# A change to a kernel

A Trainium2 kernel in Tile for eight cores. Each change is traced through the code before it is run; then its result is given, and at the end why.

## The inputs

From the reference program:

~~~python
D_MODEL = 1024
BATCH = 1
SEQ = 512
DEPTH = 1
CHUNK = 64
NORM_EPS = 1e-6
GDN_HEADS = 4
GDN_DK = 64
GDN_DV = 64
GDN_CONV = 4
DIFF_HEADS = 4
DIFF_DV = 64
DIFF_DQK = DIFF_DV // 2
Q_BLOCK = 128
SGU_GROUPS = 4
SGU_DG = 64
SGU_LEN = 128
SWA_HEADS = 4
SWA_KV_HEADS = 2
SWA_DH = 64
WINDOW = 128
WIN_CHUNKS = WINDOW // CHUNK
N_EXPERTS = 16
N_EXPERT_GROUPS = 4
EXPERTS_PER_GROUP = N_EXPERTS // N_EXPERT_GROUPS
TOP_K = 2
D_EXPERT = 512
GDN_W = GDN_HEADS * GDN_DV
DIFF_W = DIFF_HEADS * DIFF_DV
SGU_W = SGU_GROUPS * SGU_DG
SWA_W = SWA_HEADS * SWA_DH
SWA_KV_W = SWA_KV_HEADS * SWA_DH
D_MIX = GDN_W + DIFF_W + SGU_W + SWA_W
GDN_QKV = 2 * GDN_HEADS * GDN_DK + GDN_W
DIFF_QK = DIFF_HEADS * 2 * DIFF_DQK
SPLIT_SIZES = (GDN_QKV, GDN_W, GDN_HEADS, GDN_HEADS, DIFF_QK, DIFF_QK, DIFF_W, 2 * SGU_W, SWA_W, SWA_KV_W, SWA_KV_W)
D_IN = sum(SPLIT_SIZES)
kernel_name = "hybrid_parallel_heads_moe_encoder"
~~~

The reference program's inputs, by name, type and shape, before any split over the cores:

~~~text
x: bfloat16 [1, 512, 1024]
c: bfloat16 [1, 1024]
norm1: bfloat16 [1, 1024]
norm2: bfloat16 [1, 1024]
w_ada: bfloat16 [1, 1024, 6144]
b_ada: bfloat16 [1, 6144]
w_in: bfloat16 [1, 1024, 2824]
b_in: bfloat16 [1, 2824]
w_out: bfloat16 [1, 1024, 1024]
b_out: bfloat16 [1, 1024]
conv_w: bfloat16 [1, 4, 768]
a_log: bfloat16 [1, 4]
dt_bias: bfloat16 [1, 4]
gdn_norm: bfloat16 [1, 64]
lam_q1: bfloat16 [1, 32]
lam_k1: bfloat16 [1, 32]
lam_q2: bfloat16 [1, 32]
lam_k2: bfloat16 [1, 32]
diff_norm: bfloat16 [1, 64]
sgu_norm: bfloat16 [1, 4, 64]
sgu_w: bfloat16 [1, 4, 128, 128]
sgu_b: bfloat16 [1, 4, 128]
sinks: bfloat16 [1, 4]
router_w: bfloat16 [1024, 16]
router_b: bfloat16 [16]
w_gate: bfloat16 [1, 16, 1024, 512]
w_up: bfloat16 [1, 16, 1024, 512]
w_down: bfloat16 [1, 16, 512, 1024]
final_norm: bfloat16 [1024]
~~~

## The kernel

This version passes the check below. Parts that the changes do not touch are left out, as marked.

~~~python
import numpy as np
import ml_dtypes
import concourse.bass as bass
import concourse.tile as tile
from concourse import mybir
F = mybir.dt.float32
B = mybir.dt.bfloat16
ALU = mybir.AluOpType
AF = mybir.ActivationFunctionType
AX = mybir.AxisListType
RG = [list(range(8))]
EPS = 1e-6
# ... lines 13 to 16 left out
def dbg(name, ap):
    if DBG is not None:
        DBG(name, ap)
# ... lines 20 to 35 left out
def _common_consts():
    i = np.arange(128)
    a, b = i[:, None], i[None, :]
    same = lambda n: (a // n) == (b // n)
    tabs = [
        a == b,
# ... lines 42 to 48 stand in the diff
        ((b // 16) % 2 == 0) & (a == a),
        ((b // 16) % 2 == 1) & (a == a),
# ... lines 51 to 69 left out
def kernel(tc, ins, outs):
    nc = tc.nc
    V, S, G, T, Q = nc.vector, nc.scalar, nc.gpsimd, nc.tensor, nc.sync
    preln = _preln(tc, nc)
# ... lines 74 to 79 left out
    par = rng(pid & 1, 1)
# ... lines 81 to 85 left out
    import contextlib
    with contextlib.ExitStack() as st:
        P0 = st.enter_context(tc.sbuf_pool(name="p0", bufs=1))
        stx = contextlib.ExitStack()
        PX = stx.enter_context(tc.sbuf_pool(name="px", bufs=1, side="right"))
# ... lines 91 to 106 stand in the diff
        wa = ins["w_ada"][0]
        Q.dma_start(out=wada[:, 0:2048], in_=wa[:, 0:2048])
        cb = t0([128, 10 * 128], B, "cb")
        S.dma_start(out=cb[:, 0:128], in_=ctab[:, 0:128])
        xt = PX.tile([128, 4, 1024], B, name="xt")
        xv = ins["x"][0].rearrange("(t p) d -> p t d", p=128)
        vec = t0([72, 128], B, "vec")
        G.dma_start(out=vec[0:48, :], in_=ins["b_ada"][0].rearrange("(r p) -> r p", p=128))
        G.dma_start(out=vec[48:56, :], in_=ins["norm1"][0].rearrange("(r p) -> r p", p=128))
        brow = t0([1, 2824], B, "brow")
        G.dma_start(out=brow[:], in_=ins["b_in"][0:1, :])
        cwr = t0([4, 768], B, "cwr")
        G.dma_start(out=cwr[:], in_=ins["conv_w"][0])
# ... lines 120 to 143 stand in the diff
        ones = t0([128, 128], F, "ones")
        V.memset(ones[:], 1.0)
        onesb = t0([1, 128], B, "onesb")
# ... lines 147 to 152 stand in the diff
        lamv = t0([128, 4, 32], B, "lamv")
        sgw = t0([128, 128], B, "sgw")
        sgb = t0([64, 128], B, "sgb")
        vn = t0([2, 128], B, "vn")
        V.memset(vn[:], 0.0)
        kt = t0([128, 768], F, "kt")
        xo = t0([64, 1024], B, "xo")
# ... lines 160 to 163 left out
        wout = t0([128, 4, 2, 1024], B, "wout")
# ... lines 165 to 185 left out
        def heavy_loads():
            wo = ins["w_out"][0].rearrange("(two par h p) c -> two p h par c", two=2, par=2, h=4)
            for two in range(2):
                for pp in range(2):
                    Q.dma_start(out=wout[two * 64:(two + 1) * 64, :, pp, :], in_=wo[two][:, :, pp, :])
            for e in range(2):
                Q.dma_start(out=wg[:, e], in_=ins["w_gate"][0, e].rearrange("(k p) f -> p k f", p=128))
                Q.dma_start(out=wu[:, e], in_=ins["w_up"][0, e].rearrange("(k p) f -> p k f", p=128))
            for e in range(2):
# ... lines 195 to 201 stand in the diff
            PS = st1.enter_context(tc.psum_pool(name="ps", bufs=1))
            def pw(shape=(128, 512), dt=F, name="w"):
                return PW.tile(list(shape), dt, name=name, tag="w")
            def t1(shape, dt, name):
                return P1.tile(shape, dt, name=name)
            small = PS.tile([128, 512], F, name="small")
            cs = t1([128, 1], F, "cs")
# ... lines 209 to 212 left out
            snd1 = t1([128, 32], F, "snd1")
            rec1 = t1([128, 8, 32], F, "rec1")
# ... lines 215 to 217 left out
            V.tensor_copy(snd1[:], pa[:, 0:32])
            with tc.collective(replica_groups=RG, shared_outs=[rec1[:]], sems=1) as cc:
# ... lines 220 to 228 stand in the diff
            V.tensor_copy(vecT[:, 0:56], vps[:, 0:56])
            vhT = t1([128, 12], F, "vhT")
            T.transpose(vps[:, 80:84], vh[:, 0:128], identb[0:4, 0:4])
            T.transpose(vps[0:64, 84:88], vh[:, 128:192], identb[0:4, 0:4])
            V.tensor_copy(vhT[:, 0:4], vps[:, 80:84])
            V.tensor_copy(vhT[0:64, 4:8], vps[0:64, 84:88])
            ssq = t1([128, 4], F, "ssq")
# ... lines 236 to 249 left out
            rbc = t1([128, 512], F, "rbc")
            V.tensor_copy(rbc[:], rps[:])
            xT = t1([128, 8, 512], B, "xT")
# ... lines 253 to 261 left out
            V.tensor_tensor(mod[:, 0:16], mod[:, 0:16], vecT[:, 0:16], ALU.add)
            A1 = t1([128, 8], F, "A1")
            V.scalar_tensor_tensor(A1[:], mod[:, 8:16], 1.0, vecT[:, 48:56], ALU.add, ALU.mult)
            s1 = t1([128, 8, 2], B, "s1")
            V.tensor_copy(s1[:, :, 0], mod[:, 0:8])
            V.tensor_tensor(s1[:, :, 1], mod[:, 0:8], s1[:, :, 0], ALU.subtract)
            gate = t1([1, 8], F, "gate")
# ... lines 269 to 304 stand in the diff
            for m in range(32):
                T.matmul(pa2[:, 2 * m:2 * m + 2], wada[:, 2048 + m * 128:2048 + (m + 1) * 128], chl[:], start=True, stop=True)
            V.tensor_copy(snd2[:], pa2[:, 0:64])
            with tc.collective(replica_groups=RG, shared_outs=[rec2[:]], sems=1) as cc:
                (rs,) = cc.sems
                inc = cc.remote_dma_broadcast_einops(rec2[:], snd2[:], remote_sem=rs, repeat="R p f -> S p R f")
                cc.wait_inc(rs, inc, acquire=[rec2[:]])
            vps2 = pw((128, 512), B, name="vps2")
            T.transpose(vps2[:, 0:72], vec[:], identb[0:72, 0:72])
            vecU = t0([128, 72], F, "vecU")
# ... lines 315 to 320 stand in the diff
                with tc.manual_schedule(engines={ACT}):
                    _even(tc, nc, locals())
            with cmp.Else():
                with tc.manual_schedule(engines={ACT}):
                    _odd(tc, nc, locals())
            V.tensor_reduce(mod[:, 16:48], rec2[:].rearrange("p r (m two) -> p m r two", two=2), AX.XY, ALU.add)
            V.tensor_tensor(mod[:, 16:48], mod[:, 16:48], vecU[:, 16:48], ALU.add)
        dbg("mod", mod[:])
# ... lines 329 to 348 stand in the diff
            for n in names.split():
# ... lines 350 to 493 stand in the diff
        bc2 = lambda ap: ap.unsqueeze(1).to_broadcast([128, 2, 128])
# ... lines 495 to 497 left out
        def mm2(lhsT, rhs, name):
            ps = [pw(name=f"{name}{g}") for g in GR]
            for g in GR:
                for i in range(2):
                    s_ = slice(i * 128, (i + 1) * 128)
                    T.matmul(ps[g][:, s_], lhsT[g][:, s_], rhs[g][:, s_], start=True, stop=True)
            return ps
        def tr2(src, name):
            ps = [pw(name=f"{name}{g}") for g in GR]
            for g in GR:
                for i in range(2):
                    s_ = slice(i * 128, (i + 1) * 128)
# ... lines 510 to 541 left out
        ET = mask(NTg, e64, "ET", G)
        b4 = mm2(BT2, B2, "b4")
# ... lines 544 to 549 stand in the diff
        Y3 = addp(mm2(B4, Y2, "y3"), Y2, "Y3")
        Y4 = addp(mm2(B8, Y3, "y4"), Y3, "Y4")
        Z = sb(mm2(E3, Y4, "zz"), "Z", 1)
        X4 = sb(tr2(Y4, "x4"), "X4", 1)
        Y5 = addp(mm2(X4, Z, "ww"), Y4, "Y5")
        Rg = [R[:, 2 * g:2 * g + 2, :].rearrange("p t c -> p (t c)") for g in GR]
# ... lines 556 to 561 left out
        for i in range(4):
            s_ = slice(i * 128, (i + 1) * 128)
            T.matmul(aw[0:64, s_], UWs(i, 0, 64), AT[:, s_], start=True, stop=True)
        for i in range(4):
            s_ = slice(i * 128, (i + 1) * 128)
            T.matmul(po[0:64, s_], UWs(i, 64, 128), AT[:, s_], start=(i == 0), stop=True, skip_group_check=True)
        Qe = t((64, 512), "Qe")
# ... lines 569 to 582 left out
        for n in range(1, 8):
            cs_ = slice(n * 64, (n + 1) * 64)
            T.matmul(po[0:64, cs_], St[n], Qe[:, cs_], start=False, stop=True, skip_group_check=True)
            if n < 7:
# ... lines 587 to 589 left out
                V.tensor_tensor(s_n[:], sp_[0:64, 0:64], Bn[:, n, :], ALU.add)
                St.append(s_n[:])
# ... lines 592 to 627 stand in the diff
        ls = t((128, 2), "ls")
        V.tensor_reduce(ls[:], lp[:], AX.X, ALU.add)
        S.activation(ls[:], ls[:], AF.Exp)
        nlam = t((128, 1), "nlam")
        V.tensor_tensor(nlam[:], ls[:, 1:2], ls[:, 0:1], ALU.subtract)
# ... lines 633 to 641 stand in the diff
            for m in range(2):
                ps = pw(name="sc")
                T.matmul(ps[:, 0:n], zq[32 * m:32 * m + 32, qs], zk[32 * m:32 * m + 32, 0:n], start=True, stop=True)
                s_ = POB.tile([128, 512], F, name=f"s{m}")
                V.scalar_tensor_tensor(s_[:, 0:n], ps[:, 0:n], 32 ** -0.5, kt[:, 512 - n:512], ALU.mult, ALU.add)
                nm = POB.tile([128, 1], F, name=f"nm{m}")
# ... lines 648 to 656 stand in the diff
            tp = pw(name="tpp")
            for j in range(i + 1):
# ... lines 659 to 666 stand in the diff
            T.matmul(ps[:, 0:n2], zq[64:128, qs], zk[64:128, k0:k0 + n2], start=True, stop=True)
            s_ = POB.tile([128, 256], F, name="sws")
            V.scalar_tensor_tensor(s_[:, 0:n2], ps[:, 0:n2], 0.125, kt[:, 768 - n2:768], ALU.mult, ALU.add)
            nm = POB.tile([128, 1], F, name="nmw")
            V.tensor_reduce(nm[:], s_[:, 0:n2], AX.X, ALU.max)
            V.tensor_scalar(nm[:], nm[:], snk[:], -1.0, ALU.max, ALU.mult)
# ... lines 673 to 678 stand in the diff
            tp = pw(name="tpw")
            for j in range(n2 // 128):
# ... lines 681 to 704 stand in the diff
    preln = _preln(tc, nc)
    om, mod, vecU, ident, identb, ones, epst, xo = (L[n] for n in ("om", "mod", "vecU", "ident", "identb", "ones", "epst", "xo"))
    wout, wg, wu, wd, rw, rb, dt_, fnr, pairM, ch0, ch1 = (L[n] for n in ("wout", "wg", "wu", "wd", "rw", "rb", "dt_", "fnr", "pairM", "ch0", "ch1"))
    out = L["out"]
    with contextlib.ExitStack() as st:
        P2 = st.enter_context(tc.sbuf_pool(name="p2", bufs=1))
        PW = st.enter_context(tc.psum_pool(name="pw2", bufs=7))
        PSm = st.enter_context(tc.psum_pool(name="psm2", bufs=1))
        def t(shape, name, dt=F):
# ... lines 714 to 723 stand in the diff
        for k in range(8):
            T.transpose(xp[:, k * 64:(k + 1) * 64], xo[:, k * 128:(k + 1) * 128], identb[0:64, 0:64])
# ... lines 726 to 728 left out
        bk = lambda ap: ap.unsqueeze(2).to_broadcast([128, 8, 64])
        k8 = lambda ap: ap.rearrange("p (k t) -> p k t", k=8)
        V.tensor_tensor(xb[:], k8(xp[:]), bk(gb[:]), ALU.add)
        A2 = t((128, 8), "A2")
# ... lines 733 to 741 stand in the diff
            ks = slice(4 * i, 4 * i + 4)
            V.tensor_copy(x1[:, ks, :], yv[:, :, 0, :])
            V.tensor_tensor(x1[:, ks, :], x1[:, ks, :], yv[:, :, 1, :], ALU.add)
        V.tensor_tensor(x1[:], x1[:], bk(g1), ALU.mult)
        V.tensor_tensor(x1[:], x1[:], xb[:], ALU.add)
        dbg("x1", x1[:])
# ... lines 748 to 765 left out
        with tc.collective(replica_groups=RG, shared_outs=[hT[:]], sems=1) as cc:
            (rs,) = cc.sems
            inc = cc.remote_dma_broadcast_einops(hT[:], hh[:].rearrange("p k t -> p (k t)"), remote_sem=rs, repeat="R p f -> S p R f")
            cc.wait_inc(rs, inc, acquire=[hT[:]])
# ... lines 770 to 779 left out
        sv = sel[:].rearrange("p (g a b) -> p g a b", g=4, a=2)
# ... lines 781 to 805 left out
        gt = t((64, 16), "gtx")
# ... lines 807 to 813 left out
        with tc.collective(replica_groups=RG, shared_outs=[ga[:]], sems=1) as cc:
            (rs,) = cc.sems
            inc = cc.remote_dma_broadcast_einops(ga[:], gt[:], remote_sem=rs, rearrange="R (j p) (S e) -> S (R p) j e", sizes=dict(j=4, p=16, S=8, e=2))
            cc.wait_inc(rs, inc, acquire=[ga[:]])
# ... lines 818 to 837 left out
        fn = t((128, 512), "fn")
# ... lines 839 to 869 left out
        with tc.collective(replica_groups=RG, shared_outs=[yr[:]], sems=1) as cc:
            (rs,) = cc.sems
            inc = cc.remote_dma_broadcast_einops(yr[:], ypt[:].rearrange("q j (ch c) -> q (j ch) c", ch=2), remote_sem=rs,
                                                 rearrange="R (S p) jc c -> S (jc p) R c", sizes=dict(S=8, p=16))
            cc.wait_inc(rs, inc, acquire=[yr[:]])
# ... lines 875 to 889 left out
        of = t((128, 512), "of", B)
        V.scalar_tensor_tensor(of[:], x2[:], fr[:], fn[:], ALU.mult, ALU.mult)
        oa = t((128, 8, 512), "oa", B)
        with tc.collective(replica_groups=RG, shared_outs=[oa[:]], sems=1) as cc:
            (rs,) = cc.sems
            inc = cc.remote_dma_broadcast_einops(oa[:], of[:], remote_sem=rs, repeat="R q c -> S q R c")
            cc.wait_inc(rs, inc, acquire=[oa[:]])
# ... lines 897 to 901 left out
~~~

## The check

Each version is built for the chip and then run in the instruction-level simulator with its race detector on. The run must end, and the outputs must be finite and agree with the reference within bounds. A version can fail by a data race, a semaphore race, a deadlock, NaN or inf, wrong values, a read of memory that it has not written, or a refusal by the build. The simulator fills memory that was never written with NaN and refuses most reads of bytes that still belong to an earlier tile. Tile gives a tile its slot at its first write; tiles of one tag take their slots in the order in which the code first writes them, while other ready work may be reordered; a deadlock over slots is found when the kernel is built. The race detector takes semaphore waits and drains, with what follows from them, as order. Queue order serves between TensorE's matmuls and transposes, except in the row-tile case below; on another engine it does not order a compute instruction's write after an earlier compute instruction's read, whatever the distance. It also counts as data races, when nothing orders them, two engines on one PSUM bank and 32-partition quadrant, reads included; two matmuls from different row tiles of one tiling mode into one bank and quadrant; and two Pool instructions in which different Q7 cores both read or both write the same 16 partitions, the cores being counted from each operand's start partition. A wait on an engine's compute instruction covers its earlier compute instructions. Most reads of SBUF or PSUM bytes last written under another tensor's name are refused, padding included.

## Change 1, to the kernel above

~~~diff
--- before.py
+++ after.py
@@ -42,7 +42,7 @@
         (a <= b) & same(64),
         same(64),
         (a < b) & same(64),
-        same(16),
+        same(16) & (a != b),
         same(32) & ~same(16),
         same(64) & ~same(32),
         (a // 32 == b // 32) & (a % 16 == b % 16),
@@ -91,16 +91,19 @@
         def t0(shape, dt, name):
             return P0.tile(shape, dt, name=name)
         h2 = rng(pid >> 2, 1)
-        par_kv = par * (64 * h2 - 64 * h)
         segs = [
             (256 + 64 * h) + par * (1032 - 256),
             (512 + 64 * h) + par * (2312 - 512),
             (0 + 64 * h) + par * (1288 - 0),
-            (768 + 64 * h) + par * (2568 - 768) + par_kv,
-            (1800 + 64 * h) + par * (1544 - 1800),
-            (2056 + 64 * h) + par * (2696 - 2056) + par_kv,
+            (768 + 64 * h) + par * (2568 - 768 + 64 * h2 - 64 * h),
+            1544 + 64 * h,
+            2696 + 64 * h2,
+            1800 + 64 * h,
+            2056 + 64 * h,
         ]
         segs = [rng(v, 2824 - 64) for v in segs]
+        msP = contextlib.ExitStack()
+        msP.enter_context(tc.manual_schedule(engines={mybir.EngineType.Pool}))
         cT = t0([128, 1], B, "cT")
         Q.dma_start(out=cT[:], in_=ins["c"][0, :].rearrange("(p o) -> p o", o=1))
         wada = PX.tile([128, 6144], B, name="wada")
@@ -120,24 +123,24 @@
         for t in range(4):
             (S if t % 2 == 0 else Q).dma_start(out=xt[:, t, :], in_=xv[:, t, :])
         cT_ = cT
-        W = t0([128, 8, 392], B, "W")
+        W = t0([128, 8, 514], B, "W")
         wv = ins["w_in"][0].rearrange("(k p) c -> p k c", p=128)
-        for s in (4, 5, 0, 1, 2, 3):
+        for s in range(8):
             Q.dma_start(out=W[:, :, s * 64:(s + 1) * 64], in_=wv[:, :, bass.ds(segs[s], 64)])
         wab = t0([128, 8, 8], B, "wab")
         G.dma_start(out=wab[:], in_=ins["w_in"][0][:, 1024:1032].rearrange("(k p) c -> p k c", p=128))
         S.dma_start(out=cb[:, 128:], in_=ctab[:, 128:])
         Q.dma_start(out=wada[:, 2048:], in_=wa[:, 2048:])
-        G.tensor_copy(W[:, :, 384], wab[:, :, bass.ds(h, 1)].rearrange("p k o -> p (k o)"))
-        G.tensor_copy(W[:, :, 385], wab[:, :, bass.ds(h + 4, 1)].rearrange("p k o -> p (k o)"))
-        bsel = t0([1, 392], B, "bsel")
-        for s in range(6):
-            G.tensor_copy(bsel[:, s * 64:(s + 1) * 64], brow[:, bass.ds(segs[s], 64)])
-        for j in range(2):
-            G.tensor_copy(bsel[:, 384 + j:385 + j], brow[:, bass.ds(1024 + 4 * j + h, 1)])
+        bsel = t0([1, 514], B, "bsel")
         vh = t0([4, 192], B, "vh")
-        for j, o in enumerate((256, 512, 0)):
-            G.tensor_copy(vh[:, j * 64:(j + 1) * 64], cwr[:, bass.ds(o + 64 * h, 64)])
+        def picks():
+            for s in range(8):
+                G.tensor_copy(bsel[:, s * 64:(s + 1) * 64], brow[:, bass.ds(segs[s], 64)])
+            for j, o in enumerate((256, 512, 0)):
+                G.tensor_copy(vh[:, j * 64:(j + 1) * 64], cwr[:, bass.ds(o + 64 * h, 64)])
+            for j in range(2):
+                G.tensor_copy(bsel[:, 512 + j:513 + j], brow[:, bass.ds(1024 + 4 * j + h, 1)])
+                G.tensor_copy(W[:, :, 512 + j], wab[:, :, bass.ds(h + 4 * j, 1)].rearrange("p k o -> p (k o)"))
         identb = cb[:, 0:128]
         cf = t0([128, 10 * 128], F, "cf")
         ident, tri, blk64, strict, bd16, e32, e64, pairM, ch0, ch1 = [cf[:, i * 128:(i + 1) * 128] for i in range(10)]
@@ -147,6 +150,10 @@
         V.memset(onesb[:], 1.0)
         epst = t0([128, 1], F, "epst")
         V.memset(epst[:], EPS)
+        eq64 = t0([64, 64], F, "eq64")
+        V.memset(eq64[:], 4096.0 * EPS)
+        epq = t0([64, 1], F, "epq")
+        V.memset(epq[:], 64.0 * EPS * EPS)
         one1 = t0([128, 1], F, "one1")
         V.memset(one1[:], 1.0)
         bc1 = t0([128, 3], B, "bc1")
@@ -195,7 +202,7 @@
                 Q.dma_start(out=wd[:, e], in_=ins["w_down"][0, e].rearrange("(m p) c -> p m c", p=128))
         mod = t0([128, 48], F, "mod")
         rstd4 = t0([128, 4], F, "rstd4")
-        om = t0([128, 8, 2, 64], B, "om")
+        om = t0([128, 8, 2, 128], B, "om")
         with contextlib.ExitStack() as st1:
             P1 = st1.enter_context(tc.sbuf_pool(name="p1", bufs=1))
             PW = st1.enter_context(tc.psum_pool(name="pw", bufs=7))
@@ -220,9 +227,13 @@
                 (rs,) = cc.sems
                 inc = cc.remote_dma_broadcast_einops(rec1[:], snd1[:], remote_sem=rs, repeat="R p f -> S p R f")
                 cc.wait_inc(rs, inc, acquire=[rec1[:]])
-            G.tensor_copy(cf[:, 0:128], cb[:, 0:128])
+            V.tensor_copy(cf[:, 0:128], cb[:, 0:128])
+            picks()
             late_loads()
+            G.memset(om[:], 0.0)
             G.tensor_copy(cf[:, 128:], cb[:, 128:])
+            ngm = t0([128, 128], F, "ngm")
+            G.tensor_scalar(ngm[:], tri, -1.0, 1.0e30, ALU.add, ALU.mult)
             vps = pw((128, 512), B, name="vps")
             T.transpose(vps[:, 0:56], vec[0:56, :], identb[0:56, 0:56])
             vecT = t1([128, 56], F, "vecT")
@@ -269,36 +280,27 @@
             mark = Q.dma_start(out=gate[:], in_=A1[0:1, :])
             with tc.issue_after(mark.ins):
                 heavy_loads()
-            Whi = t1([128, 8, 392], B, "Whi")
-            Wlo = t1([128, 8, 392], B, "Wlo")
-            for k in range(8):
-                S.activation(Whi[:, k, 0:386], W[:, k, 0:386], AF.Copy, scale=A1[:, k:k + 1])
-                V.scalar_tensor_tensor(Wlo[:, k, 0:386], W[:, k, 0:386], A1[:, k:k + 1], Whi[:, k, 0:386], ALU.mult, ALU.subtract)
-            pZ = [pw(name=f"pz{i}") for i in range(3)]
-            for i in (2, 0, 1):
+            Whi = t1([128, 8, 514], B, "Whi")
+            Wlo = t1([128, 8, 514], B, "Wlo")
+            def wsplit(k, c0, c1):
+                S.activation(Whi[:, k, c0:c1], W[:, k, c0:c1], AF.Copy, scale=A1[:, k:k + 1])
+                V.scalar_tensor_tensor(Wlo[:, k, c0:c1], W[:, k, c0:c1], A1[:, k:k + 1], Whi[:, k, c0:c1], ALU.mult, ALU.subtract)
+            cst = t1([128, 4], F, "cst")
+            def zmat(i):
+                pz = pw(name=f"pz{i}")
                 for k in range(8):
                     for src in (Whi, Wlo):
-                        T.matmul(pZ[i][:], src[:, k, i * 128:(i + 1) * 128], xT[:, k, :],
+                        T.matmul(pz[:], src[:, k, i * 128:(i + 1) * 128], xT[:, k, :],
                                  start=(k == 0 and src is Whi), stop=(k == 7 and src is Wlo))
-                if i == 2:
-                    for ii in (2, 0, 1):
-                        for k in range(8):
-                            T.matmul(small[:, 2 * ii:2 * ii + 2], W[:, k, ii * 128:(ii + 1) * 128], s1[:, k, :],
-                                     start=(ii == 2 and k == 0), stop=False, skip_group_check=True)
-                        T.matmul(small[:, 2 * ii:2 * ii + 1], bsel[:, ii * 128:(ii + 1) * 128], onesb[:, 0:1],
-                                 start=False, stop=True, skip_group_check=True)
-                    for k in range(8):
-                        for j in range(2):
-                            T.matmul(small[:, 8:10], s1[:, k, j:j + 1].to_broadcast([128, 128]), W[:, k, 384:386],
-                                     start=False, stop=False, skip_group_check=True)
-                    T.matmul(small[:, 8:10], onesb[:], bsel[:, 384:386], start=False, stop=True, skip_group_check=True)
-                    for t in range(4):
-                        for k in range(8):
-                            for src in (Whi, Wlo):
-                                T.matmul(small[:, 16 + 2 * t:18 + 2 * t], xT[:, k, t * 128:(t + 1) * 128], src[:, k, 384:386],
-                                         start=False, stop=(k == 7 and src is Wlo), skip_group_check=True)
-            cst = t1([128, 4], F, "cst")
-            V.tensor_reduce(cst[:, 0:3], small[:, 0:6].rearrange("p (i two) -> p i two", two=2), AX.X, ALU.add)
+                sl = small[:, 2 * i:2 * i + 2]
+                for k in range(8):
+                    T.matmul(sl, W[:, k, i * 128:(i + 1) * 128], s1[:, k, :], start=False, stop=False, skip_group_check=True)
+                T.matmul(sl[:, 0:1], bsel[:, i * 128:(i + 1) * 128], onesb[:, 0:1], start=False, stop=True, skip_group_check=True)
+                V.tensor_reduce(cst[:, i:i + 1], sl, AX.X, ALU.add)
+                return pz
+            V.memset(small[:], 0.0)
+            for k in range(8):
+                wsplit(k, 0, 256)
             snd2 = t1([128, 64], F, "snd2")
             rec2 = t1([128, 8, 64], F, "rec2")
             pa2 = pw(name="pa2")
@@ -315,6 +317,7 @@
             V.tensor_copy(vecU[:], vps2[:, 0:72])
             T.transpose(vps2[:, 80:82], vn[:], identb[0:2, 0:2])
             V.tensor_copy(vhT[:, 8:10], vps2[:, 80:82])
+            msP.close()
             stx.close()
             ACT = mybir.EngineType.Activation
             with tc.If(par == 0) as cmp:
@@ -329,20 +332,15 @@
         dbg("om", om[:])
         with tc.manual_schedule(engines={mybir.EngineType.Activation}):
             _tail(tc, nc, locals())
-def _split(nc, om, r0, src):
-    V, S = nc.vector, nc.scalar
-    sv = src.rearrange("p (s t) -> p s t", s=8)
-    S.copy(om[r0:r0 + 64, :, 0, :], sv)
-    V.tensor_tensor(om[r0:r0 + 64, :, 1, :], sv, om[r0:r0 + 64, :, 0, :], ALU.subtract)
 def _even(tc, nc, L):
     V, S, G, T = nc.vector, nc.scalar, nc.gpsimd, nc.tensor
     preln = _preln(tc, nc)
-    pw, pZ, rbc, cst, small, vhT, bc1 = (L[n] for n in ("pw", "pZ", "rbc", "cst", "small", "vhT", "bc1"))
-    ident, identb, tri, blk64, strict, bd16, e32, e64 = (L[n] for n in ("ident", "identb", "tri", "blk64", "strict", "bd16", "e32", "e64"))
+    pw, rbc, cst, small, vhT, bc1 = (L[n] for n in ("pw", "rbc", "cst", "small", "vhT", "bc1"))
+    ident, identb, tri, blk64, bd16, e32, e64 = (L[n] for n in ("ident", "identb", "tri", "blk64", "bd16", "e32", "e64"))
     epst, om, rstd4 = L["epst"], L["om"], L["rstd4"]
     with tc.sbuf_pool(name="pe", bufs=1, side="right") as PE_:
         slots, slots2 = {}, {}
-        for tag, names in dict(a="z0 MS", b="z1 MI oc", c="z2 vs", d="sqt Qe", e="DT osq", f="rn orr").items():
+        for tag, names in dict(b="z0 Qe", d="z1 osq", f="ksq orr").items():
             for n in names.split():
                 slots[n] = tag
         for tag, names in dict(ga="BT Y4 V1", gc="Bm B8", ge="Y1 Y3", gf="B2 Z", gg="BT2 X4", gh="B4 UW0", gi="BT4 Y5").items():
@@ -350,144 +348,132 @@
                 slots2[n] = tag
         def t(shape, name, dt=F):
             return PE_.tile(list(shape), dt, name=name, tag=slots.get(name, name))
-        bc4 = lambda ap: ap.unsqueeze(1).to_broadcast([128, 4, 128])
         v4 = lambda ap: ap.rearrange("p (t i) -> p t i", t=4)
-        z2 = t((128, 512), "z2")
-        V.tensor_tensor(z2[:], pZ[2][:], rbc[:], ALU.mult)
-        z0 = t((128, 512), "z0")
-        V.tensor_tensor(z0[:], pZ[0][:], rbc[:], ALU.mult)
-        z1 = t((128, 512), "z1")
-        V.tensor_tensor(z1[:], pZ[1][:], rbc[:], ALU.mult)
+        W, Whi, Wlo, A1, s1, xT, bsel, onesb, zmat, ngm = (L[n] for n in ("W", "Whi", "Wlo", "A1", "s1", "xT", "bsel", "onesb", "zmat", "ngm"))
+        ones = L["ones"]
+        pz0 = zmat(0)
+        wab = t((128, 8, 2), "wabf")
+        V.tensor_tensor(wab[:], W[:, :, 512:514], A1[:].unsqueeze(2).to_broadcast([128, 8, 2]), ALU.mult)
+        wab2 = t((128, 8, 2, 2), "wab2", B)
+        V.tensor_copy(wab2[:, :, 0, :], wab[:])
+        V.tensor_tensor(wab2[:, :, 1, :], wab[:], wab2[:, :, 0, :], ALU.subtract)
+        for k in range(8):
+            for j in range(2):
+                T.matmul(small[:, 8:10], s1[:, k, j:j + 1].to_broadcast([128, 128]), W[:, k, 512:514], start=False, stop=False, skip_group_check=True)
+        T.matmul(small[:, 8:10], onesb[:], bsel[:, 512:514], start=False, stop=True, skip_group_check=True)
+        for i in range(4):
+            for k in range(8):
+                T.matmul(small[:, 16 + 4 * i:20 + 4 * i], xT[:, k, i * 128:(i + 1) * 128], wab2[:, k, :, :].rearrange("p a b -> p (a b)"),
+                         start=False, stop=(k == 7), skip_group_check=True)
+        pz1 = zmat(1)
+        cab = t((128, 2), "cab")
+        V.tensor_copy(cab[:], small[:, 8:10])
+        zab = t((128, 4, 2), "zab")
+        V.tensor_reduce(zab[:], small[:, 16:32].rearrange("p (t a b) -> p t b a", t=4, a=2), AX.X, ALU.add)
+        V.tensor_tensor(zab[:], zab[:], rstd4[:].unsqueeze(2).to_broadcast([128, 4, 2]), ALU.mult)
+        V.tensor_tensor(zab[:], zab[:], cab[:].unsqueeze(1).to_broadcast([128, 4, 2]), ALU.add)
+        V.tensor_scalar(zab[:, :, 0], zab[:, :, 0], bc1[:, 1:2], None, ALU.add)
+        V.tensor_scalar(zab[:, :, 1], zab[:, :, 1], -1.0, None, ALU.mult)
+        sp = t((128, 4, 2), "sp")
+        V.scalar_tensor_tensor(sp[:], zab[:], -1.0, zab[:], ALU.mult, ALU.min)
+        preln()
+        S.activation(sp[:], sp[:], AF.Exp)
+        S.activation(sp[:], sp[:], AF.Ln, bias=L["one1"][:])
+        V.scalar_tensor_tensor(sp[:], zab[:], 0.0, sp[:], ALU.max, ALU.add)
+        ea = t((128, 1), "ea")
+        S.activation(ea[:], bc1[:, 0:1], AF.Exp)
+        g = t((128, 4), "g")
+        V.tensor_scalar(g[:], sp[:, :, 0], ea[:], -1.0, ALU.mult, ALU.mult)
+        gB = t((128, 4, 128), "gB")
+        V.tensor_copy(gB[:], g[:].unsqueeze(2).to_broadcast([128, 4, 128]))
+        gps = pw()
+        T.matmul(gps[:, 0:4], tri, g[:], start=True, stop=True)
+        T.matmul(gps[:, 8:12], blk64, g[:], start=True, stop=True)
+        Gbc = pw()
+        for i in range(4):
+            T.matmul(Gbc[:, i * 128:(i + 1) * 128], gB[:, i, :], tri, start=True, stop=True)
+        gcl = t((128, 4), "gcl")
+        V.tensor_tensor(gcl[:], gps[:, 0:4], sp[:, :, 1], ALU.add)
+        eg = t((128, 4), "eg")
+        S.activation(eg[:], gps[:, 0:4], AF.Exp)
+        et = t((128, 4), "et")
+        V.tensor_tensor(et[:], gps[:, 8:12], gcl[:], ALU.subtract)
+        S.activation(et[:], et[:], AF.Exp)
+        E = t((128, 512), "E")
+        for i in range(4):
+            s_ = slice(i * 128, (i + 1) * 128)
+            V.scalar_tensor_tensor(E[:, s_], Gbc[:, s_], gcl[:, i:i + 1], ngm[:], ALU.subtract, ALU.min)
+        S.activation(E[:], E[:], AF.Exp)
+        EGq = t((64, 512), "EGq")
+        S.activation(EGq[:], Gbc[0:64, :], AF.Exp)
         zp0 = t((128, 516), "zp0")
         G.memset(zp0[:, 0:3], 0.0)
         zp1 = t((64, 516), "zp1")
         G.memset(zp1[:, 0:3], 0.0)
-        g2 = t((128, 512), "g2")
-        sg = t((64, 512), "sg")
-        S.activation(g2[:], z2[:], AF.Gelu_apprx_tanh, bias=cst[:, 2:3])
-        S.activation(zp0[:, 3:515], z0[:], AF.Identity, bias=cst[:, 0:1])
-        S.activation(zp1[:, 3:515], z1[0:64, :], AF.Identity, bias=cst[0:64, 1:2])
-        S.activation(sg[:], z1[64:128, :], AF.Silu, bias=cst[64:128, 1:2])
         kv = t((128, 512), "kv")
         q = t((64, 512), "q")
-        for (zp, dst, c0, n) in ((zp0, kv, 0, 128), (zp1, q, 4, 64)):
+        z0 = t((128, 512), "z0")
+        z1 = t((128, 512), "z1")
+        sg = t((64, 512), "sg")
+        def conv(zp, dst, c0, n):
             V.tensor_scalar(dst[:], zp[:, 0:512], vhT[0:n, c0:c0 + 1], None, ALU.mult)
             for j in range(1, 4):
                 V.scalar_tensor_tensor(dst[:], zp[:, j:j + 512], vhT[0:n, c0 + j:c0 + j + 1], dst[:], ALU.mult, ALU.add)
             S.activation(dst[:], dst[:], AF.Silu)
-        sqt = t((128, 512), "sqt")
-        G.tensor_tensor(sqt[0:64, :], kv[0:64, :], kv[0:64, :], ALU.mult)
-        G.tensor_tensor(sqt[64:128, :], q[:], q[:], ALU.mult)
-        nps = pw()
-        T.matmul(nps[:], blk64, sqt[:], start=True, stop=True)
-        zab = t((128, 4, 2), "zab")
-        cab = t((128, 2), "cab")
-        V.tensor_copy(cab[:], small[:, 8:10])
-        V.tensor_tensor(zab[:], small[:, 16:24].rearrange("p (t j) -> p t j", j=2), rstd4[:].unsqueeze(2).to_broadcast([128, 4, 2]), ALU.mult)
-        V.tensor_tensor(zab[:], zab[:], cab[:].unsqueeze(1).to_broadcast([128, 4, 2]), ALU.add)
-        aa = t((128, 4), "aa")
-        V.tensor_scalar(aa[:], zab[:, :, 0], bc1[:, 1:2], None, ALU.add)
-        nab = t((128, 4), "nab")
-        V.scalar_tensor_tensor(nab[:], aa[:], -1.0, aa[:], ALU.mult, ALU.min)
-        preln()
-        rn = t((128, 512), "rn")
-        S.activation(rn[:], nps[:], AF.Ln, bias=epst[:])
-        S.activation(rn[:], rn[:], AF.Exp, scale=-0.5)
-        sp = t((128, 4), "sp")
-        S.activation(sp[:], nab[:], AF.Exp)
-        S.activation(sp[:], sp[:], AF.Ln, bias=L["one1"][:])
-        V.scalar_tensor_tensor(sp[:], aa[:], 0.0, sp[:], ALU.max, ALU.add)
-        ea = t((128, 1), "ea")
-        S.activation(ea[:], bc1[:, 0:1], AF.Exp)
-        g = t((128, 4), "g")
-        V.tensor_scalar(g[:], sp[:], ea[:], -1.0, ALU.mult, ALU.mult)
-        be = t((128, 4), "be")
-        S.activation(be[:], zab[:, :, 1], AF.Exp, scale=-1.0)
-        V.tensor_scalar(be[:], be[:], 1.0, None, ALU.add)
-        V.reciprocal(be[:], be[:])
-        nbe = t((128, 4), "nbe")
-        V.tensor_scalar(nbe[:], be[:], -1.0, None, ALU.mult)
-        gps = pw()
-        T.matmul(gps[:, 0:4], tri, g[:], start=True, stop=True)
-        T.matmul(gps[:, 8:12], blk64, g[:], start=True, stop=True)
-        gc = t((128, 4), "gc")
-        V.tensor_copy(gc[:], gps[:, 0:4])
-        eg = t((128, 4), "eg")
-        S.activation(eg[:], gc[:], AF.Exp)
-        et = t((128, 4), "et")
-        V.tensor_tensor(et[:], gps[:, 8:12], gc[:], ALU.subtract)
-        S.activation(et[:], et[:], AF.Exp)
-        V.tensor_tensor(et[:], et[:], be[:], ALU.mult)
-        gB = t((128, 4, 128), "gB")
-        G.tensor_copy(gB[:], g[:].unsqueeze(2).to_broadcast([128, 4, 128]))
-        Gbc = pw()
+        V.tensor_tensor(z0[:], pz0[:], rbc[:], ALU.mult)
+        S.activation(zp0[:, 3:515], z0[:], AF.Identity, bias=cst[:, 0:1])
+        conv(zp0, kv, 0, 128)
+        ksq = t((64, 512), "ksq")
+        S.activation(ksq[:], kv[0:64, :], AF.Square)
+        KK = pw()
         for i in range(4):
-            T.matmul(Gbc[:, i * 128:(i + 1) * 128], gB[:, i, :], tri, start=True, stop=True)
-        EGq = t((64, 512), "EGq")
-        S.activation(EGq[:], Gbc[0:64, :], AF.Exp)
-        DT = t((128, 512), "DT")
+            s_ = slice(i * 128, (i + 1) * 128)
+            T.matmul(KK[:, s_], kv[0:64, s_], kv[0:64, s_], start=True, stop=True)
+        kn = pw()
         for i in range(4):
-            V.tensor_scalar(DT[:, i * 128:(i + 1) * 128], Gbc[:, i * 128:(i + 1) * 128], gc[:, i:i + 1], 0.0, ALU.subtract, ALU.min)
-        S.activation(DT[:], DT[:], AF.Exp)
-        MS = t((128, 512), "MS")
-        G.tensor_tensor(v4(MS[:]), v4(DT[:]), bc4(strict), ALU.mult)
-        MI = t((128, 512), "MI")
-        G.tensor_tensor(v4(MI[:]), v4(DT[:]), bc4(tri), ALU.mult)
-        V.tensor_tensor(kv[0:64, :], kv[0:64, :], rn[0:64, :], ALU.mult)
-        V.scalar_tensor_tensor(q[:], q[:], 0.125, rn[64:128, :], ALU.mult, ALU.mult)
-        qd = t((64, 512), "qd")
-        G.tensor_tensor(qd[:], q[:], EGq[:], ALU.mult)
+            T.matmul(kn[:, i:i + 1], ksq[:, i * 128:(i + 1) * 128], ones[0:64, 0:1], start=True, stop=True)
+        ssk = t((128, 4), "ssk")
+        V.tensor_scalar(ssk[:], kn[:, 0:4], EPS, None, ALU.add)
+        rn2 = t((128, 4), "rn2")
+        V.reciprocal(rn2[:], ssk[:])
+        nrn2 = t((128, 4), "nrn2")
+        V.tensor_scalar(nrn2[:], rn2[:], -1.0, None, ALU.mult)
+        NT = t((128, 512), "NT")
+        for i in range(4):
+            s_ = slice(i * 128, (i + 1) * 128)
+            V.scalar_tensor_tensor(NT[:, s_], KK[:, s_], nrn2[:, i:i + 1], E[:, s_], ALU.mult, ALU.mult)
         tk = pw()
         for i in range(4):
             T.transpose(tk[:, i * 128:(i + 1) * 128], kv[:, i * 128:(i + 1) * 128], ident)
-        KK = pw()
-        for i in range(4):
-            T.matmul(KK[:, i * 128:(i + 1) * 128], kv[0:64, i * 128:(i + 1) * 128], kv[0:64, i * 128:(i + 1) * 128], start=True, stop=True)
-        KQ = pw()
-        for i in range(4):
-            T.matmul(KQ[:, i * 128:(i + 1) * 128], kv[0:64, i * 128:(i + 1) * 128], q[:, i * 128:(i + 1) * 128], start=True, stop=True)
-        NT = t((128, 512), "NT")
-        for i in range(4):
-            s_ = slice(i * 128, (i + 1) * 128)
-            V.scalar_tensor_tensor(NT[:, s_], KK[:, s_], nbe[:, i:i + 1], MS[:, s_], ALU.mult, ALU.mult)
-        AT = t((128, 512), "AT")
-        for i in range(4):
-            s_ = slice(i * 128, (i + 1) * 128)
-            V.scalar_tensor_tensor(AT[:, s_], KQ[:, s_], be[:, i:i + 1], MI[:, s_], ALU.mult, ALU.mult)
+        def query_side():
+            V.tensor_tensor(z1[:], pz1[:], rbc[:], ALU.mult)
+            S.activation(zp1[:, 3:515], z1[0:64, :], AF.Identity, bias=cst[0:64, 1:2])
+            S.activation(sg[:], z1[64:128, :], AF.Silu, bias=cst[64:128, 1:2])
+            conv(zp1, q, 4, 64)
+            preln()
+            rk = t((128, 4), "rk")
+            S.activation(rk[:], ssk[:], AF.Ln)
+            S.activation(rk[:], rk[:], AF.Exp, scale=0.5)
+            tkv = v4(tk[:])
+            b64 = lambda ap: ap.unsqueeze(2).to_broadcast([128, 4, 64])
+            V.tensor_tensor(R[:, :, 0:64], tkv[:, :, 0:64], b64(eg[:]), ALU.mult)
+            V.tensor_tensor(R[:, :, 64:128], tkv[:, :, 64:128], b64(rk[:]), ALU.mult)
+            V.tensor_tensor(et[:], et[:], rn2[:], ALU.mult)
+            V.tensor_tensor(ktl[:], tkv[:, :, 0:64], b64(et[:]), ALU.mult)
+            G.tensor_tensor(qd[:], q[:], EGq[:], ALU.mult)
+            G.tensor_tensor(qsq[:], q[:], q[:], ALU.mult)
+            KQ = pw()
+            for i in range(4):
+                s_ = slice(i * 128, (i + 1) * 128)
+                T.matmul(KQ[:, s_], kv[0:64, s_], q[:, s_], start=True, stop=True)
+            for i in range(4):
+                s_ = slice(i * 128, (i + 1) * 128)
+                V.scalar_tensor_tensor(AT[:, s_], KQ[:, s_], rn2[:, i:i + 1], E[:, s_], ALU.mult, ALU.mult)
         R = t((128, 4, 128), "R")
         ktl = t((128, 4, 64), "ktl")
-        tkv = v4(tk[:])
-        b64 = lambda ap: ap.unsqueeze(2).to_broadcast([128, 4, 64])
-        V.tensor_tensor(R[:, :, 0:64], tkv[:, :, 0:64], b64(eg[:]), ALU.mult)
-        S.copy(R[:, :, 64:128], tkv[:, :, 64:128])
-        V.tensor_tensor(ktl[:], tkv[:, :, 0:64], b64(et[:]), ALU.mult)
-        gt = pw(name="gt")
-        for i in range(4):
-            T.transpose(gt[:, i * 128:(i + 1) * 128], g2[:, i * 128:(i + 1) * 128], ident)
-        vs = t((128, 4, 64), "vs")
-        S.copy(vs[:], v4(gt[:])[:, :, 64:128])
-        vsq = t((128, 4, 64), "vsq")
-        G.tensor_tensor(vsq[:], vs[:], vs[:], ALU.mult)
-        vss = t((128, 4), "vss")
-        V.tensor_reduce(vss[:], vsq[:], AX.X, ALU.add)
-        S.activation(vss[:], vss[:], AF.Ln, scale=1.0 / 64, bias=epst[:])
-        S.activation(vss[:], vss[:], AF.Exp, scale=-0.5)
-        G.tensor_tensor(vs[:], vs[:], vss[:].unsqueeze(2).to_broadcast([128, 4, 64]), ALU.mult)
-        wt = pw((128, 512), B, name="wt")
-        T.transpose(wt[:, 0:128], L["sgw"][:], identb)
-        wT = t((128, 128), "wT")
-        V.tensor_copy(wT[:], wt[:, 0:128])
-        V.memset(wT[64:128, 0:64], 0.0)
-        mx = pw(name="mx")
-        for i in range(4):
-            T.matmul(mx[0:64, i * 128:(i + 1) * 128], vs[:, i, :], wT[:], start=True, stop=True)
-        oc = t((64, 512), "oc")
-        sgn = t((64, 1), "sgn")
-        V.tensor_copy(sgn[:], vhT[64:128, 8:9])
-        V.scalar_tensor_tensor(v4(oc[:]), v4(mx[0:64, :]), sgn[:], L["sgb"][:].unsqueeze(1).to_broadcast([64, 4, 128]), ALU.mult, ALU.add)
-        G.tensor_tensor(oc[:], oc[:], g2[0:64, :], ALU.mult)
-        dbg("oc", oc[:])
-        _split(nc, om, 64, oc[:])
+        qd = t((64, 512), "qd")
+        qsq = t((64, 512), "qsq")
+        AT = t((128, 512), "AT")
         GR = (0, 1)
         gsl = [slice(g * 256, (g + 1) * 256) for g in GR]
         v2 = lambda ap: ap.rearrange("p (t i) -> p t i", t=2)
@@ -544,6 +530,7 @@
         B4 = sb(b4, "B4")
         bt4 = mm2(B2, BT2, "bt4")
         BT4 = sb(bt4, "BT4", 1)
+        query_side()
         y2 = mm2(B2, Y1, "y2")
         Y2 = addp(y2, Y1, "Y2")
         B8 = sb(mm2(BT4, B4, "b8"), "B8")
@@ -592,36 +579,42 @@
         osq = t((64, 512), "osq")
         S.activation(osq[:], po[0:64, :], AF.Square)
         ops_ = pw(name="ops")
-        T.matmul(ops_[0:64, :], blk64[0:64, 0:64], osq[:], start=True, stop=True)
+        T.matmul(ops_[0:64, :], L["eq64"][:], qsq[:], start=True, stop=False)
+        T.matmul(ops_[0:64, :], blk64[0:64, 0:64], osq[:], start=False, stop=True)
         orr = t((64, 512), "orr")
-        S.activation(orr[:], ops_[0:64, :], AF.Ln, scale=1.0 / 64, bias=epst[0:64, :])
+        S.activation(orr[:], ops_[0:64, :], AF.Ln, scale=1.0 / 64, bias=L["epq"][:])
         S.activation(orr[:], orr[:], AF.Exp, scale=-0.5)
         oF = t((64, 512), "oF")
         V.tensor_tensor(oF[:], po[0:64, :], orr[:], ALU.mult)
         V.scalar_tensor_tensor(oF[:], oF[:], vhT[0:64, 8:9], sg[:], ALU.mult, ALU.mult)
         dbg("oF", oF[:])
-        _split(nc, om, 0, oF[:])
+        _split(nc, om, 0, 0, oF[:])
+def _split(nc, om, r0, slot, src):
+    V, S = nc.vector, nc.scalar
+    sv = src.rearrange("p (s t) -> p s t", s=8)
+    S.copy(om[r0:r0 + 64, :, slot, 0:64], sv)
+    V.tensor_tensor(om[r0:r0 + 64, :, slot, 64:128], sv, om[r0:r0 + 64, :, slot, 0:64], ALU.subtract)
 def _odd(tc, nc, L):
     V, S, G, T = nc.vector, nc.scalar, nc.gpsimd, nc.tensor
     preln = _preln(tc, nc)
-    pw, pZ, rbc, cst, vhT, bc1, kt = (L[n] for n in ("pw", "pZ", "rbc", "cst", "vhT", "bc1", "kt"))
-    ident, blk64, epst, om, lamv = (L[n] for n in ("ident", "blk64", "epst", "om", "lamv"))
+    pw, rbc, cst, vhT, bc1, kt = (L[n] for n in ("pw", "rbc", "cst", "vhT", "bc1", "kt"))
+    ident, identb, blk64, epst, om, lamv, zmat, wsplit = (L[n] for n in ("ident", "identb", "blk64", "epst", "om", "lamv", "zmat", "wsplit"))
     with tc.sbuf_pool(name="po", bufs=1, side="right") as PO, tc.sbuf_pool(name="pob", bufs=3, side="right") as POB:
         def t(shape, name, dt=F):
             return PO.tile(list(shape), dt, name=name)
         v4 = lambda ap: ap.rearrange("p (t i) -> p t i", t=4)
-        zz = []
-        for i in (2, 0, 1):
-            z = t((128, 512), f"oz{i}")
-            V.tensor_tensor(z[:], pZ[i][:], rbc[:], ALU.mult)
-            S.activation(z[:], z[:], AF.Identity, bias=cst[:, i:i + 1])
-            zz.append(z)
-        zv, zq, zk = zz
-        vt = pw(name="vt")
-        for i in range(4):
-            T.transpose(vt[:, i * 128:(i + 1) * 128], zv[:, i * 128:(i + 1) * 128], ident)
-        VV = t((128, 4, 128), "VV")
-        S.copy(VV[:], v4(vt[:]))
+        zq, zk, zv, g2 = (t((128, 512), n) for n in ("zq", "zk", "zv", "g2"))
+        def evac(pz, i, z, fn):
+            V.tensor_tensor(z[:], pz[:], rbc[:], ALU.mult)
+            S.activation(z[:], z[:], fn, bias=cst[:, i:i + 1])
+        evac(zmat(0), 0, zq, AF.Identity)
+        for k in range(8):
+            wsplit(k, 384, 512)
+        evac(zmat(1), 1, zk, AF.Identity)
+        for k in range(8):
+            wsplit(k, 256, 384)
+        evac(zmat(3), 3, g2, AF.Gelu_apprx_tanh)
+        preln()
         lp = t((128, 2, 32), "lp")
         lvv = lamv[:].rearrange("p (a b) d -> p a b d", b=2)
         V.tensor_tensor(lp[:], lvv[:, :, 0, :], lvv[:, :, 1, :], ALU.mult)
@@ -633,9 +626,10 @@
         V.tensor_scalar(nlam[:], nlam[:], -0.2, None, ALU.add)
         snk = t((128, 1), "snk")
         V.tensor_copy(snk[:], bc1[:, 2:3])
-        pod = pw(name="pod")
-        pow_ = pw(name="pow")
-        for i in (3, 2, 1, 0):
+        VV = t((128, 4, 128), "VV")
+        obT = t((64, 512), "obT")
+        owT = t((64, 512), "owT")
+        def diff_a(i):
             n = (i + 1) * 128
             qs = slice(i * 128, (i + 1) * 128)
             Ps, rs = [], []
@@ -648,9 +642,13 @@
                 V.tensor_reduce(nm[:], s_[:, 0:n], AX.X, ALU.max, negate=True)
                 sm = POB.tile([128, 1], F, name=f"sm{m}")
                 S.activation(s_[:, 0:n], s_[:, 0:n], AF.Exp, bias=nm[:], accum_out=sm[:])
-                V.reciprocal(sm[:], sm[:])
                 Ps.append(s_)
                 rs.append(sm)
+            return n, qs, Ps, rs
+        def diff_b(i, st):
+            n, qs, Ps, rs = st
+            for m in range(2):
+                V.reciprocal(rs[m][:], rs[m][:])
             V.tensor_tensor(rs[1][:], rs[1][:], nlam[:], ALU.mult)
             V.tensor_scalar(Ps[0][:, 0:n], Ps[0][:, 0:n], rs[0][:], None, ALU.mult)
             V.scalar_tensor_tensor(Ps[0][:, 0:n], Ps[1][:, 0:n], rs[1][:], Ps[0][:, 0:n], ALU.mult, ALU.add)
@@ -659,8 +657,12 @@
                 T.transpose(tp[:, j * 128:(j + 1) * 128], Ps[0][:, j * 128:(j + 1) * 128], ident)
             pT = POB.tile([128, 512], F, name="pT")
             S.copy(pT[:, 0:n], tp[:, 0:n])
+            pod = pw(name="pod")
             for j in range(i + 1):
-                T.matmul(pod[0:64, qs], VV[:, j, 0:64], pT[:, j * 128:(j + 1) * 128], start=(j == 0), stop=(j == i))
+                T.matmul(pod[0:64, 0:128], VV[:, j, 0:64], pT[:, j * 128:(j + 1) * 128], start=(j == 0), stop=(j == i))
+            V.tensor_copy(obT[:, qs], pod[0:64, 0:128])
+        def swa_a(i):
+            qs = slice(i * 128, (i + 1) * 128)
             k0 = max(i - 1, 0) * 128
             n2 = (i + 1) * 128 - k0
             ps = pw(name="sw")
@@ -673,6 +675,9 @@
             sm = POB.tile([128, 2], F, name="smw")
             S.activation(s_[:, 0:n2], s_[:, 0:n2], AF.Exp, bias=nm[:], accum_out=sm[:, 0:1])
             S.activation(sm[:, 1:2], snk[:], AF.Exp, bias=nm[:])
+            return qs, k0, n2, s_, sm
+        def swa_b(i, st):
+            qs, k0, n2, s_, sm = st
             V.tensor_tensor(sm[:, 0:1], sm[:, 0:1], sm[:, 1:2], ALU.add)
             V.reciprocal(sm[:, 0:1], sm[:, 0:1])
             V.tensor_scalar(s_[:, 0:n2], s_[:, 0:n2], sm[:, 0:1], None, ALU.mult)
@@ -681,24 +686,81 @@
                 T.transpose(tp[:, j * 128:(j + 1) * 128], s_[:, j * 128:(j + 1) * 128], ident)
             pT = POB.tile([128, 256], F, name="pTw")
             S.copy(pT[:, 0:n2], tp[:, 0:n2])
+            pow_ = pw(name="pow")
             for j in range(n2 // 128):
-                T.matmul(pow_[0:64, qs], VV[:, k0 // 128 + j, 64:128], pT[:, j * 128:(j + 1) * 128], start=(j == 0), stop=(j == n2 // 128 - 1))
+                T.matmul(pow_[0:64, 0:128], VV[:, k0 // 128 + j, 64:128], pT[:, j * 128:(j + 1) * 128], start=(j == 0), stop=(j == n2 // 128 - 1))
+            S.copy(owT[:, qs], pow_[0:64, 0:128])
+        sgu = {}
+        def sgu_a():
+            gt = pw(name="gt")
+            for i in range(4):
+                T.transpose(gt[:, i * 128:(i + 1) * 128], g2[:, i * 128:(i + 1) * 128], ident)
+            vs = t((128, 4, 64), "vs")
+            S.copy(vs[:], v4(gt[:])[:, :, 64:128])
+            vsq = t((128, 4, 64), "vsq")
+            G.tensor_tensor(vsq[:], vs[:], vs[:], ALU.mult)
+            wt = pw((128, 512), B, name="wt")
+            T.transpose(wt[:, 0:128], L["sgw"][:], identb)
+            wT = t((128, 128), "wT")
+            V.tensor_copy(wT[:], wt[:, 0:128])
+            V.memset(wT[64:128, 0:64], 0.0)
+            sgu.update(vs=vs, vsq=vsq, wT=wT)
+        def sgu_b():
+            vs, vsq, wT = sgu["vs"], sgu["vsq"], sgu["wT"]
+            vss = t((128, 4), "vss")
+            V.tensor_reduce(vss[:], vsq[:], AX.X, ALU.add)
+            S.activation(vss[:], vss[:], AF.Ln, scale=1.0 / 64, bias=epst[:])
+            S.activation(vss[:], vss[:], AF.Exp, scale=-0.5)
+            G.tensor_tensor(vs[:], vs[:], vss[:].unsqueeze(2).to_broadcast([128, 4, 64]), ALU.mult)
+        def sgu_c():
+            vs, wT = sgu["vs"], sgu["wT"]
+            mx = pw(name="mx")
+            for i in range(4):
+                T.matmul(mx[0:64, i * 128:(i + 1) * 128], vs[:, i, :], wT[:], start=True, stop=True)
+            oc = t((64, 512), "oc")
+            sgn = t((64, 1), "sgn")
+            V.tensor_copy(sgn[:], vhT[64:128, 8:9])
+            V.scalar_tensor_tensor(v4(oc[:]), v4(mx[0:64, :]), sgn[:], L["sgb"][:].unsqueeze(1).to_broadcast([64, 4, 128]), ALU.mult, ALU.add)
+            G.tensor_tensor(oc[:], oc[:], g2[0:64, :], ALU.mult)
+            sgu["oc"] = oc
+        d3 = diff_a(3)
+        evac(zmat(2), 2, zv, AF.Identity)
+        d2 = diff_a(2)
+        vt = pw(name="vt")
+        for i in range(4):
+            T.transpose(vt[:, i * 128:(i + 1) * 128], zv[:, i * 128:(i + 1) * 128], ident)
+        S.copy(VV[:], v4(vt[:]))
+        w3 = swa_a(3)
+        diff_b(3, d3)
+        w2 = swa_a(2)
+        swa_b(3, w3)
+        d1 = diff_a(1)
+        diff_b(2, d2)
+        sgu_a()
+        w1 = swa_a(1)
+        swa_b(2, w2)
+        d0 = diff_a(0)
+        diff_b(1, d1)
+        sgu_b()
+        w0 = swa_a(0)
+        diff_b(0, d0)
+        swa_b(1, w1)
         osq = t((64, 512), "dsq")
-        S.activation(osq[:], pod[0:64, :], AF.Square)
+        S.activation(osq[:], obT[:], AF.Square)
         ops_ = pw(name="dops")
         T.matmul(ops_[0:64, :], blk64[0:64, 0:64], osq[:], start=True, stop=True)
-        preln()
+        sgu_c()
+        swa_b(0, w0)
         orr = t((64, 512), "dorr")
         S.activation(orr[:], ops_[0:64, :], AF.Ln, scale=1.0 / 64, bias=epst[0:64, :])
         S.activation(orr[:], orr[:], AF.Exp, scale=-0.5)
+        _split(nc, om, 64, 0, owT[:])
+        _split(nc, om, 64, 1, sgu["oc"][:])
         dn = t((64, 1), "dn")
         V.tensor_scalar(dn[:], vhT[0:64, 9:10], 0.8, None, ALU.mult)
         oF = t((64, 512), "doF")
-        V.scalar_tensor_tensor(oF[:], pod[0:64, :], dn[:], orr[:], ALU.mult, ALU.mult)
-        _split(nc, om, 0, oF[:])
-        oW = t((64, 512), "oW")
-        V.tensor_copy(oW[:], pow_[0:64, :])
-        _split(nc, om, 64, oW[:])
+        V.scalar_tensor_tensor(oF[:], obT[:], dn[:], orr[:], ALU.mult, ALU.mult)
+        _split(nc, om, 0, 0, oF[:])
 def _tail(tc, nc, L):
     import contextlib
     V, S, G, T, Q = nc.vector, nc.scalar, nc.gpsimd, nc.tensor, nc.sync
@@ -714,10 +776,10 @@
             return P2.tile(list(shape), dt, name=name)
         def pw(shape=(128, 512), dt=F, name="w"):
             return PW.tile(list(shape), dt, name=name, tag="w")
-        orx = t((128, 8, 128), "orx", B)
+        orx = t((128, 8, 2, 128), "orx", B)
         with tc.collective(replica_groups=RG, shared_outs=[orx[:]], sems=1) as cc:
             (rs,) = cc.sems
-            inc = cc.remote_dma_broadcast_einops(orx[:], om[:].rearrange("p s two t -> p s (two t)"), remote_sem=rs, rearrange="R p S f -> S p R f")
+            inc = cc.remote_dma_broadcast_einops(orx[:], om[:], remote_sem=rs, rearrange="R p S j f -> S p R j f")
             cc.wait_inc(rs, inc, acquire=[orx[:]])
         xb = t((128, 8, 64), "xb")
         xp = pw((128, 512), B, name="xp")
@@ -733,9 +795,12 @@
         V.scalar_tensor_tensor(A2[:], mod[:, 32:40], 1.0, vecU[:, 56:64], ALU.add, ALU.mult)
         yp = [pw(name=f"yp{i}") for i in range(2)]
         for dt in range(8):
-            for r in range(8):
-                T.matmul(yp[dt // 4][:, (dt % 4) * 128:(dt % 4 + 1) * 128], wout[:, r // 2, r % 2, dt * 128:(dt + 1) * 128], orx[:, r, :],
-                         start=(r == 0), stop=(r == 7))
+            ds_ = slice(dt * 128, (dt + 1) * 128)
+            dst = yp[dt // 4][:, (dt % 4) * 128:(dt % 4 + 1) * 128]
+            for h in range(4):
+                T.matmul(dst, wout[:, h, 1, ds_], orx[:, 2 * h + 1, 0, :], start=(h == 0), stop=False)
+                T.matmul(dst, wout[64:128, h, 0, ds_], orx[64:128, 2 * h + 1, 1, :], start=False, stop=False)
+                T.matmul(dst, wout[0:64, h, 0, ds_], orx[0:64, 2 * h, 0, :], start=False, stop=(h == 3))
         x1 = t((128, 8, 64), "x1")
         for i in range(2):
             yv = yp[i][:].rearrange("p (k two t) -> p k two t", two=2, t=64)
~~~

### Trace

1. Hunks in order.
- Table: `same(16)` becomes `same(16) & (a != b)`, the `bd16` columns.
- `segs`: eight entries, and Pool under `manual_schedule` until `msP.close()`.
- `W` and `bsel` grow to 514 columns; Pool copies move into `picks()`.
- New constants `eq64`, `epq`, `ngm`.
- `om` becomes [128, 8, 2, 128], and Pool zeroes it.
- `Whi`/`Wlo` have 514 columns; `wsplit` and `zmat(i)` replace `pZ`; `small` is zeroed, and its matmuls use start=False.
- `_even`: tags b, d, f; normalisation folded in; `query_side()` delayed.
- `_odd`: SGU moves here; `pod`/`pow_` become per-block tiles.
- Tail: `orx` is [128, 8, 2, 128], and each `yp` region gets three matmuls per head.

2. Columns. On even cores par=0, and segments 0..3 are 256, 512, 0, 768 (+64h): k, v, q, gate. On odd cores segments 0,1 give 1032+64h and 2312+64h, while 2,3 give 1288+64h and 768+64h+1800+64·h2−64h = 2568+64·h2. Segments 4,5 are 1544+64h and 2696+64·h2, and 6,7 are 1800+64h and 2056+64h. The largest start is 2696+64=2760 = 2824−64, inside the bound. `zmat(2)` is then the values and `zmat(3)` the SGU half, which matches `zv` and `g2`.

3. Is column 512 or 513 of `W` ever unwritten? `picks()` writes `W[:, :, 512 + j]` and `bsel[:, 512 + j:513 + j]` for j=0,1, with wab indices h and h+4. `_even` reads `W[:, :, 512:514]` after that. `wsplit` touches columns below 512 only. Even cores split 0:256 and run zmat(0) and zmat(1). Odd cores split 384:512 before zmat(3) and 256:384 before zmat(2). No read precedes its writer.

4. `small` under start=False: `V.memset(small[:], 0.0)` writes the full bank. VectorE writes leave `has_written` alone, and the Trainium skill's page on PSUM (Partial Sum Buffer) states that adding onto zero and overwriting give the same result. zmat(0) uses columns 0:2, zmat(3) uses 6:8, the gate constants 8:10, and 16+4i:20+4i runs to 32. The columns are disjoint and no later start=True touches this bank. The K=1 bias matmuls use row tile 0, in a mode with no other row tile present. That is sound.

5. Masking arithmetic. `ngm` = (tri−1)·1e30, so 0 inside and −1e30 outside; after `ALU.min` and Exp, E is finite or 0. E keeps the diagonal where `MS` was strict. Does the diagonal leak into the solve? `bd16` now excludes a==b, and e32 and e64 are off-diagonal. AT wants the diagonal. `sp[:, :, 1]` is softplus(−b) = −ln(sigmoid(b)), so subtracting `gcl` brings beta in. `ngm` reads `tri` from `cf` just after the Pool copy of `cf`, on the same 128 partitions, so each Q7 core reads its own writes.

6. PSUM slots in `_even`, 7 of tag w: pz0, pz1, gps, Gbc, KK, kn, tk make seven. By the solver, pz0, gps, Gbc, KK and kn have their readers queued, leaving pz1 and tk held and five free. b4 and bt4 take four and are evacuated by the lines before `query_side()`; KQ then needs one. No cycle shows. SBUF tags: z0's only reader is the Identity activation before Qe; z1's readers are in `query_side()` before osq; ksq's are the `kn` matmuls before orr.

7. In `_even`, `ops_[0:64, :]` receives `eq64` (64 rows from partition 0, start=True) and then `blk64[0:64, 0:64]` (also partitions 0:64). One row tile, one group, so queue order suffices.

8. `_odd` score matmuls: `zq[32 * m:32 * m + 32]` writes a fresh `pw` tile for each m, so row tiles 0 and 32 sit in different banks. `sw` uses rows 64:128 alone in its bank. `pod` and `pow_` contract over all 128 partitions.

9. `om`: every byte is zeroed, then `_split` writes slot 0 or 1 at r0. Even cores write rows 0:64 of slot 0. Odd cores write rows 0:64 and 64:128 of slot 0, and rows 64:128 of slot 1. Free layout is hi in 0:64, lo in 64:128, which `yv`'s "two t" sums. In `_split`, `sv` starts at partition 0 and om at 64; Tile adds the waits for two SBUF inputs in different quadrants. `wout` index par=1 pairs with DIFF/SWA, rows 64:128 of par=0 with SGU, rows 0:64 with GDN, so the algebra is right.

10. Tail matmuls. Take dt=0, h=0; `dst` = yp[0][:, 0:128], 128 partitions, all four quadrants of one bank:
- `wout[:, h, 1, ds_]` with `orx[:, 2 * h + 1, 0, :]`: K=128, full array, start=True.
- `wout[64:128, h, 0, ds_]` with `orx[64:128, 2 * h + 1, 1, :]`: K=64, operands start at partition 64, so the row tile is at row 64.
- `wout[0:64, h, 0, ds_]` with `orx[0:64, 2 * h, 0, :]`: K=64, row tile at row 0.
The second and third are different row tiles of one 64-row mode, both into `dst`. What orders them? Both are TensorE instructions issued back to back with no other engine between, so only queue order stands. The PSUM page says different row tiles may not access one bank at once and that software must synchronise; two such writes raise a collision or give wrong sums. Tile gives two TensorE instructions queue order only, and its safety note excepts exactly row tiles writing one bank.

11. Does a wait come in indirectly? The rhs waits on the collective are met before the first matmul; `wout` is loaded long before; `yp` readers come later. At h=1 (middle) a full-array matmul comes first, then the same adjacent pair; at h=3, dt=7 the pair recurs in yp[1]. That is 32 pairs. The removed loop used `wout[:, r // 2, r % 2, ...]`, always K=128, and had no such pair.

12. Weighing. Column picks, zeroed PSUM, tags and masks hold on the printed lines; total SBUF space cannot be formed. The tail pair is unordered on every schedule, with program-fixed adjacency and the same bank and quadrants, and the check counts it as a data race. The forecast is a data race reported at the `yp` matmuls in `_tail`.

Verdict before the run: it fails with a data race (chance of passing: 5 in 100).

### Result

The version failed with a data race.

~~~text
concourse.bass_interp.WorkerRaceCondition: Worker process crashed during simulation: 1 (exit code 1), 2 (exit code 1), 3 (exit code 1), 5 (exit code 1), 6 (exit code 1), 7 (exit code 1)
Worker 1 raised bass_rust.PsumBankConflict: PSUM bank conflict (core 0): PE WRITE(yp0_1396) and the earlier PE WRITE(yp0_1396) both use PSUM bank 6, partitions 0-31, and nothing orders them: the earlier instruction is PE instruction #513 and engine PE is only synchronized with PE instructions through #493. PSUM collision: two Tensor Engine matmuls from different row tiles (stationary operands at SBUF partitions 64 and 0, tiling mode 64x128) write the same PSUM bank quadrant (partitions 0-127 and 0-127) without ordering. The PE array runs different row tiles of one tiling mode concurrently; on  [cut]
Prior Instruction I-1399 :  PE Matmult out=[dt.float32@yp0_1396_set:[[512, 128], [1, 128]]] in=[dt.bfloat16@orx_1376_set+131456:[[2048, 64], [1, 128]], dt.bfloat16@wout_167_set+524288:[[8192, 64], [1, 128]]] start_tensor_calc=False stop_tensor_calc=False tile_size=(64, 128) tile_position=(64, 0) ldweights=False  layer=timed_kernel
Current Instruction I-1400 :  PE Matmult out=[dt.float32@yp0_1396_set:[[512, 128], [1, 128]]] in=[dt.bfloat16@orx_1376_set:[[2048, 64], [1, 128]], dt.bfloat16@wout_167_set:[[8192, 64], [1, 128]]] start_tensor_calc=False stop_tensor_calc=False tile_size=(64, 128) tile_position=(0, 0) ldweights=False  layer=timed_kernel
Prior Instruction Traceback:
File "kernel.py", line 334, in kernel
_tail(tc, nc, locals())
File "kernel.py", line 802, in _tail
T.matmul(dst, wout[64:128, h, 0, ds_], orx[64:128, 2 * h + 1, 1, :], start=False, stop=False)
~~~

## Trying a fix

Step 10 found this fault. I-1399 is its second matmul, with stationary rows from partition 64, and I-1400 its third, with rows from partition 0, both into yp0, bank 6, in mode 64x128. The message is cut after the concurrency sentence. A repair must remove the pair of row tiles. The zeroed halves of `om` permit K=128 in both.

~~~diff
--- before.py
+++ after.py
@@ -800,6 +800,6 @@
             for h in range(4):
                 T.matmul(dst, wout[:, h, 1, ds_], orx[:, 2 * h + 1, 0, :], start=(h == 0), stop=False)
-                T.matmul(dst, wout[64:128, h, 0, ds_], orx[64:128, 2 * h + 1, 1, :], start=False, stop=False)
-                T.matmul(dst, wout[0:64, h, 0, ds_], orx[0:64, 2 * h, 0, :], start=False, stop=(h == 3))
+                T.matmul(dst, wout[:, h, 0, ds_], orx[:, 2 * h + 1, 1, :], start=False, stop=False)
+                T.matmul(dst, wout[:, h, 0, ds_], orx[:, 2 * h, 0, :], start=False, stop=(h == 3))
         x1 = t((128, 8, 64), "x1")
         for i in range(2):
~~~

All matmuls into `yp` then use the full array, so queue order serves. The added rows are zeros: odd cores never write rows 0:64 of slot 1, even cores never write rows 64:128 of slot 0, and Pool zeroes all of `om` before it is sent. The weights there are finite, so the sums keep their values. No tile or bank is added. The risk is a second fault behind the first, such as wrong values from the folded normalisation; it weighs little. Chance of passing: 88 in 100.

The patched version passed the check.

The run confirms that the full-height operands end the race and keep the values; the patched version was not run on a chip. This cures the fault, adding no wait, and keeps the three matmuls per head and the new layout. It gives up the half-height row tiles. "A repair must remove the pair of row tiles" is too strong: one PSUM tile for each row tile, summed later, would also separate the writes. No other printed place needs mending.

## Why change 1 failed

The deciding rule is on the Trainium skill's page on PSUM (Partial Sum Buffer): different row tiles of one mode may not access one bank at once, and software has to supply the order. The replaced loop used all 128 partitions in every matmul, so it had one row tile.

A chip would be harmed too: the page gives error 1004 for such writes at four or more fp32 columns, and `dst` has 128.

The trace in hindsight. The forecast was right. Steps 10 and 11 decided it, and both hold on the finding; the recount of 8·4 = 32 pairs holds too.

Step 11's "loaded long before" rests partly on the scheduling of `heavy_loads()`, and step 6 leans on solver lines left out. Neither carries the finding. The pass of the patched version, which differs from the failing one only in the two matmuls, settles for the check the doubts of steps 2 to 9: the column picks, the zeroed `small`, the slots and tags, and the layout of `om`. It also settles the SBUF total that step 12 left open.

To carry over. When matmuls that contract over only part of the partitions write one PSUM bank and quadrant, check whether any two of them, adjacent or not, use different row tiles of the same mode with nothing but queue order between them. Queue order does not serve there, while full height over zeroed rows and finite weights avoids the hazard.
